# A change to a kernel

A Trainium2 kernel in raw Bass for eight cores. Each change is traced through the code before it is run; then its result is given, and at the end why.

## The inputs

From the reference program:

~~~python
D_MODEL = 1024
BATCH = 8
SEQ = 2048
DEPTH = 2
DEC_BATCH = 32
DEC_SEQ = 8
PAST_LEN = 8192
PAGE_SIZE = 128
N_A_LAYERS = DEPTH // 2
N_B_LAYERS = DEPTH - N_A_LAYERS
EPS = 1e-6
FFN_DIM = 2688
GLA_HEADS = 4
GLA_DK = D_MODEL // 2 // GLA_HEADS
GLA_DV = D_MODEL // GLA_HEADS
GLA_RANK = 16
GLA_TAU = 16.0
GLA_CHUNK = 64
GLA_QK = GLA_HEADS * GLA_DK
GLA_V = GLA_HEADS * GLA_DV
GLA_IN = 2 * GLA_QK + GLA_V + GLA_RANK + GLA_V
HEAD_DIM = 64
N_KV_HEADS = 4
HEADS_PER_GROUP = 4
DIL_GROUPS = ((128, 1), (512, 4), (2048, 16))
N_GROUPS = len(DIL_GROUPS)
N_Q_HEADS = N_GROUPS * HEADS_PER_GROUP
MAX_WINDOW = max(w for w, _ in DIL_GROUPS)
Q_BLOCK = 128
ROPE_THETA = 10000.0
kernel_name = 'yoco_gla_dilated_window_decoder_step'
def setup_inputs(seed: int = 0) -> dict:
    key = jax.random.key(seed)
    ks = jax.random.split(key, 19)
    def nrm(k, shape, scale):
        return jax.random.normal(k, shape, jnp.float32) * scale
    win_len = min(MAX_WINDOW, PAST_LEN)
    return {
        'x_prompt': nrm(ks[0], (BATCH, SEQ, D_MODEL), 1.0),
        'x_sample': nrm(ks[1], (DEC_BATCH, DEC_SEQ, D_MODEL), 1.0),
        'state_gla': nrm(ks[2], (N_A_LAYERS, DEC_BATCH, GLA_HEADS, GLA_DK, GLA_DV), 0.5),
        'cache_k_win': nrm(ks[3], (DEC_BATCH, win_len, N_KV_HEADS, HEAD_DIM), 1.0),
        'cache_v_win': nrm(ks[4], (DEC_BATCH, win_len, N_KV_HEADS, HEAD_DIM), 1.0),
        'norm_gains': 1.0 + nrm(ks[5], (DEPTH, 3, D_MODEL), 0.05),
        'ffn_w_in': nrm(ks[6], (DEPTH, 2, D_MODEL, 2 * FFN_DIM), D_MODEL ** -0.5),
        'ffn_w_out': nrm(ks[7], (DEPTH, 2, FFN_DIM, D_MODEL), FFN_DIM ** -0.5),
        'gla_w_in': nrm(ks[8], (N_A_LAYERS, D_MODEL, GLA_IN), D_MODEL ** -0.5),
        'gla_w_gate2': nrm(ks[9], (N_A_LAYERS, GLA_RANK, GLA_QK), GLA_RANK ** -0.5),
        'gla_b_gate': 2.0 + nrm(ks[10], (N_A_LAYERS, GLA_QK), 0.5),
        'gla_out_norm': 1.0 + nrm(ks[11], (N_A_LAYERS, GLA_DV), 0.05),
        'gla_w_out': nrm(ks[12], (N_A_LAYERS, GLA_V, D_MODEL), GLA_V ** -0.5),
        'kv_norm': 1.0 + nrm(ks[13], (D_MODEL,), 0.05),
        'kv_w': nrm(ks[14], (D_MODEL, 2 * N_KV_HEADS * HEAD_DIM), D_MODEL ** -0.5),
        'k_norm': 1.0 + nrm(ks[15], (HEAD_DIM,), 0.05),
        'attn_w_q': nrm(ks[16], (N_B_LAYERS, D_MODEL, N_Q_HEADS * HEAD_DIM), D_MODEL ** -0.5),
        'q_norm': 1.0 + nrm(ks[17], (N_B_LAYERS, HEAD_DIM), 0.05),
        'attn_w_out': nrm(ks[18], (N_B_LAYERS, N_Q_HEADS * HEAD_DIM, D_MODEL), (N_Q_HEADS * HEAD_DIM) ** -0.5),
    }
~~~

## The kernel

This version passes the check below. Parts that the changes do not touch are left out, as marked.

~~~python
import numpy as np
import concourse.bass as bass
import concourse.mybir as mybir
from concourse.bass_utils import run_bass_kernel_spmd
F32 = mybir.dt.float32
BF16 = mybir.dt.bfloat16
AF = mybir.ActivationFunctionType
ALU = mybir.AluOpType
AX = mybir.AxisListType
PE, ACT, DVE, PL, SP = ENGS = ("pe", "act", "dve", "pool", "sp")
EPS = 1e-6
QSC = float(128 ** -0.5)
NF = 21
NV0 = 10
# ... lines 15 to 20 stand in the diff
B_ONE, B_ID, B_BD, B_RM, B_M2, B_MG2, B_MS, B_SMK, B_MN, B_SC, B_END = 0, 128, 256, 384, 512, 1024, 1152, 1184, 1208, 1304, 1816
A_SQ, A_G, A_SCS, A_END = 0, 4, 68, 196
GCOL = {"f0": 0, "gla": 8, "f1": 16, "kv": 48, "f2": 24, "q": 32, "f3": 40}
FORM = ("f0", "f1", "f2", "f3")
NORM = {"f0": 0, "gla": 1, "f1": 2, "kv": 3, "f2": 3, "q": 4, "f3": 5}
AFTER = (1, 3, 4, 6)
def every(start, n, step=1):
    return slice(start, start + (n - 1) * step + 1, step)
def width(t):
    return 32 if t == SMP else 512
def c_act(n):
    return 0.19 + n * 0.00084
def c_dve(n, rate=1):
    return 0.16 + n / (960.0 * rate)
def c_mm(count, n):
    return count * max(n / 2400.0 + 0.0026, 0.0265)
class Plan:
    DMA_BW = 315e3
    DMA_LAT = 3.2
# ... lines 40 to 43 left out
    def __init__(self):
        self.order = {e: [] for e in ENGS}
        self.value = {}
        self.count = {}
        self.end = {}
        self.on = {}
# ... lines 50 to 54 left out
    def ready(self, eng, after, idle=True):
        t = self.free[eng] if idle else 0.0
        for a in after:
            if a in self.end and not (eng == PE and self.on[a] == PE):
                t = max(t, self.end[a])
        return t
    def place(self, step):
        eng, name, cost, after, nbytes, shape, sem = step
        t0 = self.ready(eng, after)
# ... lines 64 to 68 left out
        if nbytes:
            self.dma_free = max(self.dma_free, t0 + cost) + nbytes / self.DMA_BW
            end = self.dma_free + self.DMA_LAT
        else:
            end = t0 + cost + (0.25 if eng == PE else 0.12)
        self.order[eng].append(name)
        self.count[sem] = self.count.get(sem, 0) + (16 if nbytes else 1)
        self.value[name] = (sem, self.count[sem])
        self.end[name] = end
        self.on[name] = eng
    def spawn(self, gen, rank, base=None):
        self.seq += 1
        self.live.append([rank, self.seq, gen, None, None, base or (lambda: 0), None])
    def urgency(self, th):
        eng, _, _, after, _, shape, _ = th[3]
        rank = th[0] + th[5]()
        if eng == PE and shape != FULL:
            if shape == self.shape:
                rank -= 50
            elif sum(t[3] is not None and t[3][5] == shape and self.ready(PE, t[3][3]) <= self.free[PE] for t in self.live) < 2 \
                    and self.free[PE] < self.ready(PE, after):
                rank += 100
        if eng in (ACT, DVE):
            return (self.ready(eng, after, False) + self.FAVOUR * rank, th[1])
        return (-1e9 + rank, th[1])
    def begin(self, th):
        eng, _, _, after, _, _, _ = th[3]
        t = self.ready(eng, after)
        if eng == PE and th[5]() == -20:
            for a in after:
                if a[0] == "w":
                    t = max(t, self.end[a] + self.ROOM)
        return t
    def run(self):
        while self.live:
            self.live.sort(key=lambda h: (h[0] + h[5](), h[1]))
            moved = False
            for th in list(self.live):
                while th[3] is None:
                    if th[4] is not None:
# ... lines 109 to 121 left out
                    else:
                        eng, name, cost, after, nbytes, shape, sem, own = item
                        if own and th[6] is not None:
                            after = after + [th[6]]
                        th[3] = (eng, name, cost, after, nbytes, shape, sem)
            cands = [(self.begin(th), th) for th in self.live if th[3] is not None]
# ... lines 128 to 136 left out
def do(eng, name, cost, after=(), nbytes=0, shape=FULL, sem=None, own=True):
    return (eng, name, cost, list(after), nbytes, shape, sem or SEM_OF[name[0]], own)
def need(cond):
    return ("need", cond)
class Stock:
# ... lines 142 to 144 left out
        self.at, self.before = {}, {}
    def time(self, i):
        return max([self.plan.end[a] for a in self.by[i]], default=0.0)
    def get(self, user, n=1, cls=None, limit=99):
        def take():
# ... lines 150 to 152 left out
            for _ in range(n):
                i = min(self.idle, key=lambda i: (self.time(i), i))
                self.idle.remove(i)
                got.append(i)
            self.held[cls] = self.held.get(cls, 0) + n
            self.at[user] = got
            self.before[user] = [a for i in got for a in self.by[i]]
            return True
        yield need(take)
        return self.at[user]
    def put(self, i, by, cls=None):
        self.by[i] = tuple(by)
        self.idle.append(i)
        self.held[cls] -= 1
class Unit:
    def __init__(self, src, n, users, uid):
        self.src, self.n, self.left, self.uid = src, n, users, uid
# ... lines 170 to 175 stand in the diff
for sem_, kinds_ in {
    "pe_norm": "ns nb n0", "pe_ffn_in": "fa fg fu f4", "pe_ffn_out": "fo", "pe_gate": "lr ga", "pe_gla_v": "gv", "pe_gla_qk": "gq kt",
    "pe_rec": "ra rk ro", "pe_gla_r": "gr e3", "pe_gla_o": "go", "pe_kv": "kk kvv", "pe_rope": "p4 p5", "pe_q": "qq",
    "pe_scores": "as xs", "pe_pv": "ap xp", "pe_oproj": "op", "pe_smp": "h6 so ss",
    "act_sq": "sq", "act_rs": "r1 r2", "act_ffn": "s1 s2 s3 h1 h2 h3", "act_gate": "gl g1 g2 g3 g4", "act_copy": "vca kca",
    "act_rec": "sb rc uf", "act_r": "z1 z2 z3 e1 e4 e5", "act_rope": "p1 p2 p6 p8 pb vf", "act_exp": "ax xe", "act_on": "ao xo", "act_n": "n1 n2",
    "act_smp": "sc sx wm",
    "dve_sq": "sqd sa", "dve_h": "ha", "dve_ffn": "m1 m2 h4 h5 h7", "dve_x": "ev", "dve_gate": "gs gd q1 q2", "dve_copy": "vcd kcd dk",
    "dve_rec": "rm ru", "dve_r": "z4 z5 z6 e2", "dve_rope": "p3 p7 p9 pa vg", "dve_mask": "am xm", "dve_z": "az xz", "dve_q": "nq",
    "dve_smp": "sk su", "dve_once": "one neg zv qs", "pool_once": "zk zu zs zd", "pool_z": "zz",
}.items():
    for kind_ in kinds_.split():
        SEM_OF[kind_] = sem_
class Memory:
    def __init__(self, nc):
        def din(name, shape):
            return nc.dram_tensor(name, list(shape), F32, kind="ExternalInput").ap()
        def dout(name, shape):
            return nc.dram_tensor(name, list(shape), F32, kind="ExternalOutput").ap()
# ... lines 195 to 197 left out
        self.st_in = din("st", [16, 128, 256])
        self.ck = din("ck", [4, 128, 3328])
        self.cv = din("cv", [4, 128, 3328])
        self.wfi = din("wfi", [4 * NF, 128, 2048])
        self.wfo = din("wfo", [32, 128, 2688])
        self.wgl = din("wgl", [16, 128, 2048])
        self.wlr = din("wlr", [128, 256])
        self.gg2 = din("gg2", [128, 512])
        self.wkv = din("wkv", [2, 128, 2048])
        self.wqd = din("wqd", [3, 128, 2048])
        self.wod = din("wod", [4, 128, 1536])
        self.cbd = din("cbd", [128, B_END])
        self.cfd = din("cfd", [128, A_END])
        self.rpd = din("rpd", [4, 2, 128, 512])
        self.rsd = din("rsd", [128, 64])
        self.y_p = dout("y_p", [4, 128, 4096])
        self.y_s = dout("y_s", [128, 256])
        self.stp_o = dout("stp", [4, 128, 256])
        self.sts_o = dout("sts", [16, 128, 256])
        self.kp_o = dout("kp", [2, 128, 2048])
# ... lines 218 to 223 stand in the diff
        self.SM = A("SM", [128, 8], F32)
        self.WLR = A("WLR", [128, 8, 32], BF16)
        self.WG2 = A("WG2", [128, 512], BF16)
        self.U = A("U", [128, 4, 256], F32)
        self.Sbf = A("Sbf", [128, 4, 256], BF16)
        self.KT = A("KT", [128, 2, 2048], BF16)
        self.Vg0 = A("Vg0", [128, NV0, 256], BF16)
        self.Vg1 = A("Vg1", [128, 3, 4, 256], BF16)
        self.Vg2 = A("Vg2", [128, 16, 256], BF16)
        PST = nc.alloc_psum_tensor("pst", [128, 8, 512], F32)
        self.PS = [PST[:, b, :] for b in range(8)]
        xb = [A("x%d" % i, [128, 8, 512], F32) for i in range(2)]
        hb = [A("h%d" % i, [128, 8, 512], BF16) for i in range(2)]
        rb = [A("r%d" % i, [128, 11264], BF16) for i in range(2)]
        pb = A("pb", [128, NPB, 512], F32)
# ... lines 239 to 256 left out
        self.prod = [r[:, 0:NF * width(t)].rearrange("p (j n) -> p j n", j=NF) for t, r in enumerate(self.R)]
        self.cell = [r[:, 0:8192].rearrange("p (h c w) -> p h c w", h=4, c=4) for r in self.R[:4]]
        self.of = [r[:, 0:8192].bitcast(F32).rearrange("p (h c f w) -> p h c f w", h=4, c=4, f=2) for r in self.R[:4]]
# ... lines 260 to 264 left out
        self.Z = [r[:, 9216:11264].bitcast(F32).rearrange("p (c n) -> p c n", c=2) for r in self.R[:4]] \
            + [rsb[:, 768:896].bitcast(F32).rearrange("p (c n) -> p c n", c=2)]
        self.P = [[hb[t % 2][:, 2 * k:2 * k + 2, :].rearrange("p a n -> p (a n)") for k in range(4)] for t in range(4)]
        KA, KB = self.KT[:, 0, 512:2048], self.KT[:, 1, 512:2048]
        self.s_qT = KB[:, 0:128].rearrange("p (h n) -> p h n", h=4)
        self.s_kT = KB[:, 128:256].rearrange("p (h n) -> p h n", h=4)
        self.s_kd = KB[:, 256:384].rearrange("p (h n) -> p h n", h=4)
        self.s_vv = KA[:, 0:1024]
        self.s_ktok = KA[0:32, 1024:1536].rearrange("p (h w) -> p h w", h=4)
        self.s_kms = KB[:, 384:896].rearrange("p (h w) -> p h w", h=4)
        self.s_am = KB[:, 896:1024].rearrange("p (h w) -> p h w", h=4)
        self.s_glr = KB[:, 1024:1056]
        self.s_oT = rsb[:, 0:512].bitcast(F32).rearrange("p (m n) -> p m n", m=8)
        self.s_uT = rsb[:, 512:768].rearrange("p (m n) -> p m n", m=8)
        self.s_vf = rsb[0:32, 0:512].bitcast(F32)
        self.s_q = rsb[:, 0:384].rearrange("p (c h n) -> p c h n", c=6, h=2)
# ... lines 281 to 291 stand in the diff
                add("fi%d" % f, j, M.wfi[f * NF + j], 2048)
            for m in range(8):
                add("fo%d" % f, m, M.wfo[f * 8 + m], 2688)
                if (t, f) == (3, 3) and m % 2 == 0:
                    order[0].append(order[1].pop())
        ffn(0)
        for gi, kind in enumerate(("v", "qk", "r", "o")):
            for i in range(4):
                add(kind, i, M.wgl[gi * 4 + i], 2048)
            if t == 0 and kind == "qk":
                for s in range(4):
                    add("S0", s, M.st_in[s * 4:(s + 1) * 4].rearrange("h p d -> p h d"), 2048, 1)
                    add("S0b", s, None, 1024, 1)
        ffn(1)
        for i in range(2):
            add("kv", i, M.wkv[i], 2048)
        ffn(2)
        for i in range(3):
            add("wq", i, M.wqd[i], 2048)
        if t == 0:
            for s in range(4):
                add("ck", s, M.ck[s], 3328, 1)
                add("cv", s, M.cv[s], 3328, 1)
        for i in range(4):
            add("wo", i, M.wod[i], 1536)
        ffn(3)
    return units, order
def sq_of(t, n, m):
    return ("sqd" if (t, n) == (0, 0) and m % 2 else "sq", t, n, m)
def prod_of(t, f, j):
    return ("h7", f, j // 4 * 4) if t == SMP and f and j < NF - 1 else ("m2", t, f, j)
def gate_of(t, f, j):
    if t == SMP:
        return ("fu", t, f, j), ("fu", t, f, j)
    return (("fa", t, f, 7), ("fa", t, f, 7)) if j == 0 else (("fg", t, f, j), ("fu", t, f, j))
class Work(Plan):
# ... lines 328 to 333 stand in the diff
        self.flips = 0
        self.engine_of = {}
        self.stored = [0] * 4
    def did(self, *name):
        return name in self.end
    def rank(self, t):
        if t == SMP:
            return lambda: -20
        if t % 2:
            return lambda: 10
        return lambda: 0 if self.prog[0] - self.prog[1] <= 2048 * LEADS[t // 2][self.stage[t]] else 20
    def stock(self, t):
        return self.spool if t == SMP else self.pool
    def either(self):
        self.flips ^= 1
        return ACT if self.flips else DVE
    def use(self, t, kind, i):
        u = self.units[(0 if t == SMP else t, kind, i)]
        yield need(lambda: u.ready)
        if t != SMP:
            self.prog[t % 2] += u.n
        return u
    def leave(self, u, *names):
        u.ends.extend(names)
        u.left -= 1
    def weights(self, ring):
        live, off = [], 0
        yield need(lambda: self.did("x", 0, 3))
        for k, u in enumerate(self.lists[ring]):
            if off + u.n > RING or u.uid[1] == "ck":
                off = 0
# ... lines 365 to 371 stand in the diff
            u.over = [o for _, _, o in over]
            t, kind, i = u.uid
            u.gates = []
            if kind == "fi0" and t == 0 and i < 2:
                u.gates = [("x", 0, (1, 3)[i])]
            elif kind == "fi0" and t == 1 and i < 4:
                ahead = self.units[(0, "fi0", (14, 16, 18, 20)[i])]
                yield need(lambda: ahead.ready)
# ... lines 380 to 392 stand in the diff
            after = []
            if prev is not None:
                after = [("y", prev, m) for m in (2 * q, 2 * q + 1)]
                yield need(lambda: all(a in self.end for a in after))
            if t == SMP:
                yield need(lambda: self.did("c0"))
            if t == 1:
                u = self.units[(0, "fi0", (5, 7, 9, 11)[q])]
                yield need(lambda: u.ready)
                after = [u.name]
            yield do(ACT if t == 0 and q % 2 else SP, ("x", t, q), 0.1, after, width(t) * 1024, sem="x%s_%d" % ("s" if t == SMP else t % 2, q))
        if t == 0:
            self.spawn(self.squares(t, range(0, 8, 2)), -1, self.rank(t))
            self.spawn(self.squares(t, range(1, 8, 2)), -1, self.rank(t))
        else:
            if t == SMP:
# ... lines 409 to 414 left out
    def square(self, t, n, m):
        w = width(t)
        src = ("x", t, 0 if t == SMP else m // 2) if n == 0 else ("ev", t, n, m)
        sq = sq_of(t, n, m)
        yield do(DVE if sq[0] == "sqd" else ACT, sq, c_dve(w) if sq[0] == "sqd" else c_act(w), [src], own=False)
# ... lines 420 to 427 left out
    def factor(self, t, n):
        w = width(t)
        if (t, n) == (0, 0):
# ... lines 431 to 433 left out
            for m in range(8):
                yield need(lambda: sq_of(0, 0, m) in self.end)
# ... lines 436 to 450 left out
    def apply(self, t, s, free=True):
# ... lines 452 to 459 left out
        self.spawn(go(), -2, self.rank(t))
# ... lines 461 to 463 left out
    def ffn(self, t, f):
        n, s = width(t), FORM[f]
        pool = self.stock(t)
        def post(j):
            g, up = gate_of(t, f, j)
            yield from pool.get(("ffn", t, f, j), 1, (t % 2, "ffn"), 4)
            key = ("fi", t, f, j)
# ... lines 471 to 494 left out
        if four:
            for j in range(0, NF - 1, 4):
                us = []
                for z in range(4):
                    us.append((yield from self.use(t, "fi%d" % f, j + z)))
# ... lines 500 to 504 left out
                self.spawn(post4(j), -3, self.rank(t))
        for j in ([NF - 1] if four else range(NF)):
            u = yield from self.use(t, "fi%d" % f, j)
            key = ("fi", t, f, j)
# ... lines 509 to 520 left out
            self.spawn(post(j), -3, self.rank(t))
        yield need(lambda: all(prod_of(t, f, j) in self.end for j in range(14)))
        for m in range(8):
            u = yield from self.use(t, "fo%d" % f, m)
            key = ("fo", t, f, m)
            yield from self.banks.get(key)
            for q in range(3):
                js = range(7 * q, 7 * q + 7)
                yield need(lambda: all(prod_of(t, f, j) in self.end for j in js))
                yield do(PE, ("fo", t, f, m, q), c_mm(7, n), [prod_of(t, f, j) for j in js] + [u.name] + self.banks.before[key])
            self.leave(u, ("fo", t, f, m, 2))
            self.spawn(self.add_fo(t, f, m), -4, self.rank(t))
    def add_fo(self, t, f, m):
        n = AFTER[f]
        yield do(DVE, ("ev", t, n, m), c_dve(width(t)), [("fo", t, f, m, 2)])
        self.banks.put(self.banks.at[("fo", t, f, m)][0], [("ev", t, n, m)])
        if n == 6:
            yield do(SP, ("y", t, m), 0.1, [], width(t) * 512, sem="y%s_%d" % ("s" if t == SMP else t % 2, m))
# ... lines 539 to 544 left out
    def lowrank(self, t):
        yield from self.banks.get(("lr", t))
        for q in range(2):
            yield need(lambda: all(self.did("ha", t, "gla", kt) for kt in range(4 * q, 4 * q + 4)))
            yield do(PE, ("lr", t, q), 0.02 + c_mm(1, width(t)), [("ha", t, "gla", 4 * q + 3)] + self.banks.before[("lr", t)], shape=QCOLS)
    def gla(self, t):
# ... lines 551 to 568 left out
        self.spawn(gate(), -5, self.rank(t))
# ... lines 570 to 574 left out
        for hp in range(2):
# ... lines 576 to 579 left out
            for c in range(4):
# ... lines 581 to 583 left out
                self.spawn(vpost(hp, c, self.either()), -3, self.rank(t))
# ... lines 585 to 602 left out
        for hd in range(4):
            u = yield from self.use(t, "qk", hd)
# ... lines 605 to 609 left out
            self.spawn(qkpost(hd), -4, self.rank(t))
            if hd % 2:
                self.spawn(self.recur(t, hd // 2), -5, self.rank(t))
# ... lines 613 to 639 left out
        self.spawn(squares_out(), -5, self.rank(t))
        for hd in range(4):
            u = yield from self.use(t, "r", hd)
            for f in range(2):
# ... lines 644 to 646 left out
                self.spawn(rpost(hd, f), -4, self.rank(t))
            self.leave(u, ("gr", t, hd, 1))
        yield need(lambda: all(self.did("z6", t, m // 2, m % 2) for m in range(8)))
        for q in range(4):
            u = yield from self.use(t, "o", q)
            for z in range(2):
# ... lines 653 to 655 left out
                self.spawn(self.add_lin(t, 2, 2 * q + z, key), -4, self.rank(t))
            self.leave(u, ("go", t, q, 1))
    def recur(self, t, hp):
# ... lines 659 to 661 left out
        yield need(lambda: all(("k", t, hd) in self.engine_of and self.engine_of["k", t, hd] in self.end for hd in hs))
        for c in range(4):
            yield need(lambda: ("v", t, hp, c) in self.engine_of and self.engine_of["v", t, hp, c] in self.end)
# ... lines 665 to 677 left out
        if t == 3:
            yield do(ACT, ("uf", hp), 2 * c_act(256))
            yield do(SP, ("st", hp), 0.1, [], 262144, sem="stp%d" % hp)
    def gla_s(self):
# ... lines 682 to 708 left out
        for hd in range(4):
            u = yield from self.use(t, "qk", hd)
# ... lines 711 to 727 left out
        for s in range(4):
# ... lines 729 to 740 left out
            yield do(SP, ("sd", s), 0.1, [], 524288, sem="sts%d" % s)
            self.leave(us, ("sd", s), ("sc", s))
# ... lines 743 to 764 left out
        for q in range(4):
            u = yield from self.use(t, "o", q)
            for z in range(2):
# ... lines 768 to 770 left out
                self.spawn(self.add_lin(t, 2, 2 * q + z, key), -4, self.rank(t))
            self.leave(u, ("go", t, q, 1))
    def tables(self, t, which):
# ... lines 774 to 776 left out
        for z in range(2):
            yield do(SP, ("tb", t, which, z), 0.1, self.pool.before[("tab", t, which)], 262144, sem="tab%d%d" % (t % 2, z))
    def rotate(self, t, w, bank, b, limit, write):
# ... lines 780 to 785 left out
        yield do(DVE, ("p3", t, w), c_dve(n), [("tb", t, which, 0)])
# ... lines 787 to 792 left out
        yield do(DVE, ("p7", t, w), c_dve(n), [("p5", t, w), ("tb", t, which, 1)])
# ... lines 794 to 800 left out
        pool.put(a, [("pb", t, w), ("ko", t, w)] if w < 2 else [("pa", t, w)], (t % 2, "rope"))
# ... lines 802 to 807 left out
    def kv(self, t):
        n, bk = width(t), self.banks
        left = [2]
        def kpost(w):
            def write():
# ... lines 813 to 815 left out
                yield do(SP, ("ko", t, w), 0.1, [], n * 512, sem="ko%s%d" % ("s" if t == SMP else t % 2, w))
            yield from self.rotate(t, w, ("kk", t, 7), bk.at[("kk", t)][w], 3, write)
            left[0] -= 1
            if left[0] == 0:
                self.give_tables(t, 0, (0, 1))
        u = yield from self.use(t, "kv", 0)
        yield from bk.get(("kk", t), 2)
        for kt in range(8):
            yield need(lambda: self.did("ha", t, "kv", kt))
            yield do(PE, ("kk", t, kt), c_mm(2, n), [("ha", t, "kv", kt), u.name] + bk.before[("kk", t)])
        for w in range(2):
            self.spawn(kpost(w), -4, self.rank(t))
        self.leave(u, ("kk", t, 7))
        u = yield from self.use(t, "kv", 1)
        for bp in range(1 if t == SMP else 2):
            yield from bk.get(("kvv", t, bp))
            yield do(PE, ("kvv", t, bp), c_mm(8 if t == SMP else 16, 256), [u.name] + bk.before[("kvv", t, bp)])
            self.spawn(self.vpost(t, bp), -4, self.rank(t))
        self.leave(u, ("kvv", t, bp))
    def vpost(self, t, bp):
        bk, n = self.banks, width(t)
        if t == SMP:
# ... lines 838 to 840 left out
            yield do(SP, ("vo", t, bp), 0.1, [("vf", t, bp)], 32768, sem="vs", own=False)
# ... lines 842 to 846 left out
        yield do(SP, ("vo", t, bp), 0.1, [("vf", t, bp)], 262144, sem="vo%d%d" % (t % 2, bp), own=False)
        self.pool.put(self.pool.at[("vf", t, bp)][0], [("vo", t, bp)], (t % 2, "vf"))
        self.stored[t] += 1
        if self.stored[t] == 2:
            yield do(PL, ("v1", t), 1.0, [("vo", t, 0), ("vo", t, 1)], 524288, sem="vg1%d" % (t % 2))
            yield do(PL, ("v2", t), 1.0, [("vo", t, 0), ("vo", t, 1)], 524288, sem="vg2%d" % (t % 2))
    def queries(self, t):
        n, bk = width(t), self.banks
        left = [6]
        def qpost(w):
# ... lines 857 to 860 left out
            left[0] -= 1
            if left[0] == 0:
                self.give_tables(t, 1, range(2, 8))
        if t == SMP:
            yield do(DVE, ("qs",), 0.2, [("fo", t, 2, 7, 2)])
        for q in range(3):
            u = yield from self.use(t, "wq", q)
# ... lines 868 to 871 left out
            for z in range(2):
                self.spawn(qpost(2 + 2 * q + z), -4, self.rank(t))
            self.leave(u, ("qq", t, q, 7))
    def attention(self, t):
        bk = self.banks
        yield do(PL, ("zz", t), 2.0, [("fo", t, 2, 7, 2)])
        left = [12]
        def worker(slot):
            for i in range(slot, 12, 4):
# ... lines 881 to 897 left out
                left[0] -= 1
        yield need(lambda: self.did("v2", t) and self.did("pb", t, 0) and self.did("pb", t, 1))
        for s in range(4):
            self.spawn(worker(s), -5 + 0.1 * s, self.rank(t))
        yield need(lambda: left[0] == 0)
# ... lines 903 to 910 left out
    def project(self, t):
        n, bk = width(t), self.banks
        for q in range(4):
            u = yield from self.use(t, "wo", q)
            for z in range(2):
# ... lines 916 to 918 left out
                self.spawn(self.add_lin(t, 5, 2 * q + z, key), -4, self.rank(t))
            self.leave(u, ("op", t, q, 1))
    def attention_s(self):
        t, bk = SMP, self.banks
        for s in range(4):
            uk, uv = (yield from self.use(t, "ck", s)), (yield from self.use(t, "cv", s))
            if s == 0:
                yield need(lambda: all(self.did("pa", t, w) for w in range(8)) and self.did("pb", t, 0) and self.did("pb", t, 1))
# ... lines 927 to 939 left out
    def tile(self, t):
        yield from self.load_x(t)
        yield need(lambda: self.did("c0"))
        yield from self.norm(t, "f0")
        yield from self.ffn(t, 0)
        yield need(lambda: self.did("c4"))
# ... lines 946 to 954 left out
        self.apply(t, "kv", False)
        yield from self.kv(t)
# ... lines 957 to 968 left out
    def prologue(self):
        def landed(j):
            u = self.units[(0, "fi0", j)]
            return need(lambda: u.ready)
        yield do(DVE, ("one",), 0.2)
        yield do(ACT, ("wm",), 1.5)
        yield need(lambda: self.did("x", 0, 3))
        yield do(SP, ("c0",), 0.1, [], A_END * 512, sem="c0")
        yield do(PL, ("zk",), 2.4)
        yield do(PL, ("zu",), 2.0)
        yield do(PL, ("zs",), 1.0)
        yield do(PL, ("zd",), 0.2)
        yield landed(16)
        yield do(PL, ("c1",), 1.0, [], (B_END - B_ID) * 512, sem="c1")
        yield landed(18)
        yield do(PL, ("c2",), 1.0, [], 262144, sem="c2")
        yield do(PL, ("c3",), 1.0, [], 131072, sem="c3")
        yield do(SP, ("c4",), 0.1, [], 32768, sem="c4")
        yield do(DVE, ("neg",), 0.1)
        yield do(DVE, ("zv",), 0.4)
# ... lines 989 to 994 stand in the diff
        self.run()
        return self
class Waits:
    def __init__(self, e):
        self.e, self.seen = e, {}
    def wait_ge(self, sem, value):
        if self.seen.get(sem.name, 0) < value:
            self.seen[sem.name] = value
            self.e.wait_ge(sem, value)
def counters(nc, W):
    sems = {s: nc.alloc_semaphore(s) for s in W.count}
    dmas = {W.value[n][0] for n in W.order[SP] + [n for e in ENGS for n in W.order[e] if n[0] in ("x", "w", "v1", "v2", "c1", "c2", "c3")]}
    def D(*name):
        s, v = W.value[name]
        return sems[s], v
    def I(*name):
        s, _ = W.value[name]
        return sems[s], 16 if s in dmas else 1
    return sems, D, I
def tensor_program(e, M, W, D, I):
    w = Waits(e)
    PS, bank, before = M.PS, W.banks.at, W.banks.before
# ... lines 1017 to 1019 left out
    def unit(t, kind, i):
        u = W.units[(0 if t == SMP else t, kind, i)]
# ... lines 1022 to 1024 left out
    def mm(out, pairs, start=True, stop=True):
        last = len(pairs) - 1
        for i, (l, r) in enumerate(pairs):
            ins = e.matmul(out, lhsT=l, rhs=r, start=(start and i == 0), stop=(stop and i == last))
        return ins
    def nb(k):
        if k == 0:
            w.wait_ge(*D("one"))
        for _ in range((72, 12, 46)[k]):
# ... lines 1034 to 1047 left out
    def halves(t, f, j):
        bs = bank["fi", t, f, j]
        return (PS[bs[0]], PS[bs[1]]) if t != SMP else (PS[bs[0]][:, 0:32], PS[bs[0]][:, 32:64])
    def fa(t, f, kt):
        v = unit(t, "fi%d" % f, 0).rearrange("p (kt c) -> p kt c", kt=8)
        if kt == 0:
            free(("fi", t, f, 0))
        w.wait_ge(*D("ha", t, FORM[f], kt))
        for z, out in enumerate(halves(t, f, 0)):
            ins = mm(out, [(v[:, kt, z * 128:(z + 1) * 128], M.h[t][:, kt, :])], kt == 0, kt == 7)
        ins.then_inc(*I("fa", t, f, kt))
    def fg(t, f, j, z=0):
        v = unit(t, "fi%d" % f, j).rearrange("p (kt c) -> p kt c", kt=8)
        if z == 0:
            free(("fi", t, f, j))
# ... lines 1063 to 1066 left out
    def f4(f, j):
        vs = [unit(SMP, "fi%d" % f, j + z).rearrange("p (kt c) -> p kt c", kt=8) for z in range(4)]
# ... lines 1069 to 1081 left out
    def fo(t, f, m, q):
        v = unit(t, "fo%d" % f, m).rearrange("p (kt c) -> p kt c", kt=NF)
        if q == 0:
            free(("fo", t, f, m))
# ... lines 1086 to 1088 left out
        mm(PS[bank["fo", t, f, m][0]][:, 0:width(t)], [(v[:, j, :], M.prod[t][:, j, :]) for j in js], q == 0, q == 2).then_inc(*I("fo", t, f, m, q))
# ... lines 1090 to 1121 left out
    def gq(t, hd, z):
        v = unit(t, "qk", hd).rearrange("p (kt c) -> p kt c", kt=8)
# ... lines 1124 to 1165 left out
    def ro(t, hp, c):
# ... lines 1167 to 1170 left out
        elif t:
# ... lines 1172 to 1236 left out
    def kk(t, kt):
        v = unit(t, "kv", 0).rearrange("p (kt c) -> p kt c", kt=8)
        if kt == 0:
            free(("kk", t))
        w.wait_ge(*D("ha", t, "kv", kt))
        for z, b in enumerate(bank["kk", t]):
            ins = mm(PS[b][:, 0:width(t)], [(v[:, kt, z * 128:(z + 1) * 128], M.h[t][:, kt, :])], kt == 0, kt == 7)
        ins.then_inc(*I("kk", t, kt))
    def kvv(t, bp):
        v = unit(t, "kv", 1).rearrange("p (kt c) -> p kt c", kt=8)
# ... lines 1247 to 1269 left out
    def qq(t, q, kt):
        v = unit(t, "wq", q).rearrange("p (kt c) -> p kt c", kt=8)
# ... lines 1272 to 1274 left out
        for z, b in enumerate(bank["qq", t, q]):
# ... lines 1276 to 1285 left out
    def scores(t, i):
# ... lines 1287 to 1293 left out
        if g < 2:
            for bi, (k0, st, _) in enumerate(key_blocks(t, i)):
                for jj in range(2):
                    for hp in range(2):
                        ins = e.matmul(PS[bs[hp]][:, bi * 256 + jj * 128:bi * 256 + jj * 128 + 128],
                                       lhsT=M.KT[hp * 64:hp * 64 + 64, jj, every(k0, 128, st)],
# ... lines 1300 to 1310 left out
    def pv(t, i):
# ... lines 1312 to 1318 left out
        elif g == 1:
# ... lines 1320 to 1322 left out
        if g < 2:
# ... lines 1324 to 1326 left out
            for bi, (_, _, V) in enumerate(kbs):
# ... lines 1328 to 1370 left out
    def xp(s):
# ... lines 1372 to 1380 left out
        first = True
        for (blk, g, qs) in M.s_blocks:
            for jj in range(2):
                e.matmul(ov[:, :, jj, g, qs], lhsT=V3[:, blk, jj * 128:(jj + 1) * 128], rhs=P4[:, :, jj, g, qs],
                         start=first, stop=False, skip_group_check=True)
                first = False
# ... lines 1387 to 1391 left out
    def op(t, q, z):
        v = unit(t, "wo", q).rearrange("p (kt c) -> p kt c", kt=6)
# ... lines 1394 to 1397 left out
    kinds = {"nb": nb, "n0": n0, "ns": ns, "fa": fa, "fg": fg, "fu": fu, "f4": f4, "h6": h6, "fo": fo, "lr": lr, "ga": ga, "gv": gv, "gq": gq,
             "kt": kt, "ra": ra, "rk": rk, "ro": ro, "so": so, "ss": ss, "e3": e3, "gr": gr, "go": go, "kk": kk, "kvv": kvv, "p4": p4, "p5": p5,
             "qq": qq, "as": scores, "ap": pv, "xs": xs, "xp": xp, "op": op}
    for name in W.order[PE]:
        kinds[name[0]](*name[1:])
def scalar_program(e, M, W, D, I):
# ... lines 1404 to 1434 left out
    def s1(t, f, j):
        vacant(t, ("ffn", t, f, j))
        w.wait_ge(*D(*gate_of(t, f, j)[0]))
        act(buf(t, ("ffn", t, f, j)), PS[bank["fi", t, f, j][0]][:, 0:width(t)], AF.Exp, -1.0).then_inc(*I("s1", t, f, j))
# ... lines 1439 to 1458 left out
    def gl(t):
        w.wait_ge(*D("lr", t, 1))
        if t == SMP:
            w.wait_ge(*D("zk"))
            e.copy(out=M.s_glr, in_=PS[bank["lr", t][0]][:, 0:32]).then_inc(*I("gl", t))
        else:
            vacant(t, ("glr", t))
            e.copy(out=buf(t, ("glr", t))[:, 0:256].bitcast(BF16), in_=PS[bank["lr", t][0]]).then_inc(*I("gl", t))
# ... lines 1467 to 1490 left out
    def vca(t, hp, c):
        w.wait_ge(*D("gv", t, hp, c, 1))
        p = PS[bank["gv", t, hp, c][0]]
        if t == SMP:
            w.wait_ge(*D("zk"))
            ins = e.copy(out=M.s_vv[0:32, hp * 512:(hp + 1) * 512], in_=p[0:32, :])
        else:
            ins = e.copy(out=M.cell[t][:, 2 * hp:2 * hp + 2, c, 256:512], in_=p.rearrange("p (a w) -> p a w", a=2))
        ins.then_inc(*I("vca", t, hp, c))
    def kca(t, hd):
        w.wait_ge(*D("kt", t, hd))
        e.copy(out=M.ktok[t][:, hd, :, :], in_=PS[bank["kt", t, hd][0]].bitcast(BF16)[:, 0:512].rearrange("p (c w) -> p c w", c=4)).then_inc(*I("kca", t, hd))
# ... lines 1503 to 1508 left out
        ins.then_inc(*I("sb", t, hp, c))
    def rc(t, hp, c):
        w.wait_ge(*D("ro", t, hp, c))
        e.copy(out=M.of[t][:, 2 * hp:2 * hp + 2, c, :, :].rearrange("p a f w -> p a (f w)"),
               in_=PS[bank["ro", t, hp, c][0]].rearrange("p (a w) -> p a w", a=2)).then_inc(*I("rc", t, hp, c))
    def uf(hp):
        w.wait_ge(*D("ru", 3, hp, 3))
        for hd in (2 * hp, 2 * hp + 1):
            ins = e.mul(M.U[:, hd, :], M.U[:, hd, :], M.dec[3][:, hd, 3:4])
        ins.then_inc(*I("uf", hp))
    def sc(s):
        us, ub = W.units[(0, "S0", s)], W.units[(0, "S0b", s)]
        w.wait_ge(*D(*us.name))
        for o in ub.over:
            if o.name:
# ... lines 1524 to 1529 stand in the diff
        e.copy(out=M.s_oT[:, :, s * 8:s * 8 + 8], in_=PS[bank["so", s][0]][:, 0:64].rearrange("p (m n) -> p m n", m=8)).then_inc(*I("sx", s))
    s_sq = M.spb[:, 8:10, :].rearrange("p a n -> p (a n)").bitcast(BF16)
    def e1(t, k):
        if t == SMP:
            for s in range(4):
                w.wait_ge(*D("sx", s))
            if k:
                w.wait_ge(*D("e3", t, 0))
            act(s_sq.rearrange("p (h n) -> p h n", h=4), M.s_oT[:, k::2, :], AF.Square, 1.0 / 16).then_inc(*I("e1", t, k))
        else:
            vacant(t, ("sqo", t, k))
            w.wait_ge(*D("rc", t, k // 2, 3))
            act(buf(t, ("sqo", t, k)).bitcast(BF16), M.of[t][:, k].rearrange("p c f w -> p (c f w)"), AF.Square, 1.0 / 16).then_inc(*I("e1", t, k))
    def e4(t, hd=None):
        if t == SMP:
# ... lines 1545 to 1589 left out
    def p2(t, r):
        n = width(t)
        w.wait_ge(*D("c0"))
# ... lines 1593 to 1601 left out
    def pb(t, r):
# ... lines 1603 to 1610 left out
        e.copy(out=dst, in_=buf(t, ("rope", t, r), 1)).then_inc(*I("pb", t, r))
    def vf(t, bp):
        w.wait_ge(*D("kvv", t, bp))
        if t == SMP:
            ins = e.copy(out=M.s_vf, in_=PS[bank["kvv", t, bp][0]][0:32, 0:256])
        else:
            vacant(t, ("vf", t, bp))
            ins = e.copy(out=buf(t, ("vf", t, bp)), in_=PS[bank["kvv", t, bp][0]])
# ... lines 1619 to 1631 left out
    def ao(t, i):
        w.wait_ge(*D("ap", t, i))
        p = PS[bank["ap", t, i][0]]
        if i < 8:
            cols = every(128 * i, 128) if i < 4 else every(i - 4, 128, 4)
            g = i // 4
            ins = e.copy(out=M.On[t][:, 2 * g:2 * g + 2, cols], in_=p[:, 0:256].rearrange("p (a w) -> p a w", a=2))
        else:
            o = p[:, 0:256].rearrange("p (a r w) -> p a r w", a=2, r=4)
            for jj in range(2):
                ins = e.copy(out=M.On[t][:, 4 + jj, :].rearrange("p (i r) -> p r i", r=16)[:, 4 * (i - 8):4 * (i - 8) + 4, :], in_=o[:, jj])
# ... lines 1643 to 1657 left out
    def xo(s):
# ... lines 1659 to 1661 left out
        for hp in range(2):
            rows = slice(64 * hp, 64 * hp + 64)
            ins = e.copy(out=On[rows, :, :, 8 * s:8 * s + 8], in_=ov[rows, hp])
        ins.then_inc(*I("xo", s))
    kinds = {"wm": wm, "x": x, "sq": sq, "r1": r1, "r2": r2, "s1": s1, "s2": s2, "s3": s3, "h1": h1, "h2": h2, "h3": h3, "gl": gl, "g1": g1, "g2": g2,
             "g3": g3, "g4": g4, "vca": vca, "kca": kca, "sb": sb, "rc": rc, "uf": uf, "sc": sc, "sx": sx, "e1": e1, "e4": e4, "e5": e5, "z1": z1,
             "z2": z2, "z3": z3, "p1": p1, "p2": p2, "p6": p6, "p8": p8, "pb": pb, "vf": vf, "ax": ax, "ao": ao, "n1": n1, "n2": n2, "xe": xe, "xo": xo}
    for name in W.order[ACT]:
        kinds[name[0]](*name[1:])
def vector_program(e, M, W, D, I):
# ... lines 1672 to 1684 left out
    def neg():
        w.wait_ge(*D("c0"))
# ... lines 1687 to 1699 left out
    def ha(t, s, m):
        w.wait_ge(*D("c0"))
# ... lines 1702 to 1706 left out
    def m1(t, f, j):
        w.wait_ge(*D("s3", t, f, j))
        b = buf(t, ("ffn", t, f, j))
        tt(b, b, PS[bank["fi", t, f, j][0]][:, 0:width(t)], ALU.mult).then_inc(*I("m1", t, f, j))
    def m2(t, f, j):
        w.wait_ge(*D("m1", t, f, j))
        w.wait_ge(*D(*gate_of(t, f, j)[1]))
        up = PS[bank["fi", t, f, j][0]][:, 32:64] if t == SMP else PS[bank["fi", t, f, j][1]]
# ... lines 1715 to 1722 left out
    def h7(f, j):
        w.wait_ge(*D("h6", f, j))
        if f == 2:
            w.wait_ge(*D("vo", SMP, 0))
        e.tensor_copy(out=M.prod[SMP][:, j:j + 4, :].rearrange("p a n -> p (a n)"), in_=PS[bank["h6", f, j][0]].bitcast(BF16)[:, 0:128]).then_inc(*I("h7", f, j))
    def ev(t, n, m):
        n_ = width(t)
        if n in AFTER:
            f = AFTER.index(n)
            w.wait_ge(*D("fo", t, f, m, 2))
            ins = stt(M.x[t][:, m, :], PS[bank["fo", t, f, m][0]][:, 0:n_], 0.5, M.x[t][:, m, :], ALU.mult, ALU.add)
# ... lines 1734 to 1740 left out
    def gs(t, hd):
        w.wait_ge(*D("g2", t, hd))
        if t == SMP:
            w.wait_ge(*D("c0"))
# ... lines 1745 to 1809 left out
    def ru(t, hp, c):
# ... lines 1811 to 1815 left out
        elif t:
# ... lines 1817 to 1830 left out
    def su(s, hp):
        w.wait_ge(*D("ss", s, hp))
        w.wait_ge(*D("sc", s))
        S0 = W.units[(0, "S0", s)].ap.bitcast(F32).rearrange("p (h w) -> p h w", h=4)
# ... lines 1835 to 1870 left out
    def table(t, r, z):
        if t == SMP:
            w.wait_ge(*D("c4"))
            return M.stabs[:, z * 32:(z + 1) * 32]
        w.wait_ge(*D("tb", t, int(r > 1), z))
        return M.pb[W.pool.at["tab", t, int(r > 1)][z]]
    def p3(t, r):
        w.wait_ge(*D("c0"))
# ... lines 1879 to 1968 left out
    def qs():
        w.wait_ge(*D("fo", SMP, 2, 7, 2))
        e.memset(M.R[SMP][:, 0:384], 0.0).then_inc(*I("qs"))
    kinds = {"one": one, "neg": neg, "zv": zv, "qs": qs, "sqd": sqd, "sa": sa, "ha": ha, "m1": m1, "m2": m2, "h4": h4, "h5": h5, "h7": h7, "ev": ev, "gs": gs, "gd": gd,
             "q1": q1, "q2": q2, "dk": dk, "vcd": vcd, "kcd": kcd, "rm": rm, "ru": ru, "sk": sk, "su": su, "e2": e2, "z4": z4, "z5": z5, "z6": z6,
             "p3": p3, "p7": p7, "p9": p9, "pa": pa, "vg": vg, "am": am, "az": az, "nq": nq, "xm": xm, "xz": xz}
    for name in W.order[DVE]:
        kinds[name[0]](*name[1:])
def gpsimd_program(e, M, W, D, I):
    w = Waits(e)
    def weights(ring, k):
        u = [u for u in W.lists[ring] if u.name == ("w", ring, k)][0]
        for name in u.gates:
            w.wait_ge(*D(*name))
        for o in u.over:
            if o.name:
# ... lines 1985 to 1990 stand in the diff
        e.memset(M.KT[:, :, 512:2048], 0.0).then_inc(*I("zk"))
    def zu():
        e.memset(M.U[:], 0.0).then_inc(*I("zu"))
    def zs():
        e.memset(M.Sbf[:], 0.0).then_inc(*I("zs"))
    def zd():
        e.memset(M.dec[1][:], 1.0).then_inc(*I("zd"))
    def c1():
        e.dma_start(out=M.CB[:, B_ID:], in_=M.cbd[:, B_ID:]).then_inc(*I("c1"))
    def c2():
        e.dma_start(out=M.WG2[:], in_=M.gg2[:, :]).then_inc(*I("c2"))
    def c3():
        e.dma_start(out=M.WLR[:].rearrange("p a b -> p (a b)"), in_=M.wlr[:, :]).then_inc(*I("c3"))
    def zz(t):
        w.wait_ge(*D("fo", t, 2, 7, 2))
        e.memset(M.Z[t], 0.0).then_inc(*I("zz", t))
    def v1(t):
        for bp in range(2):
            w.wait_ge(*D("vo", t, bp))
        e.dma_start(out=M.Vg1[:, t % 3].rearrange("p r w -> p (r w)"),
                    in_=M.vp_o[t * 512:(t + 1) * 512, :].rearrange("(p r) w -> p (r w)", r=4)).then_inc(*I("v1", t))
    def v2(t):
        for bp in range(2):
            w.wait_ge(*D("vo", t, bp))
        e.dma_start(out=M.Vg2[32 * t:32 * t + 32].rearrange("p r w -> p (r w)"),
                    in_=M.vp_o[t * 512:(t + 1) * 512, :].rearrange("(p r) w -> p (r w)", r=16)).then_inc(*I("v2", t))
    kinds = {"w": weights, "zk": zk, "zu": zu, "zs": zs, "zd": zd, "c1": c1, "c2": c2, "c3": c3, "zz": zz, "v1": v1, "v2": v2}
    for name in W.order[PL]:
        kinds[name[0]](*name[1:])
def sync_program(e, M, W, D, I, sems):
    w = Waits(e)
    def x(t, q):
# ... lines 2023 to 2025 left out
        if t == 1:
            w.wait_ge(*D(*W.units[(0, "fi0", (5, 7, 9, 11)[q])].name))
        elif t > 1:
# ... lines 2029 to 2031 left out
    def c0():
        e.dma_start(out=M.CF[:], in_=M.cfd[:, :]).then_inc(*I("c0"))
    def c4():
        e.dma_start(out=M.stabs[:], in_=M.rsd[:, :]).then_inc(*I("c4"))
    def tb(t, which, z):
# ... lines 2037 to 2039 left out
        e.dma_start(out=M.pb[k], in_=M.rpd[t, z]).then_inc(*I("tb", t, which, z))
    def ko(t, r):
        w.wait_ge(*D("pa", t, r))
        src = M.sp1[W.spool.at["rope", t, r][1]] if t == SMP else M.pb[W.pool.at["rope", t, r][1]]
        dst = M.ks_o[r] if t == SMP else M.kp_o[r][:, t * 512:(t + 1) * 512]
        e.dma_start(out=dst, in_=src).then_inc(*I("ko", t, r))
    def vo(t, bp):
        w.wait_ge(*D("vf", t, bp))
        if t == SMP:
            e.dma_start(out=M.vs_o[:, :], in_=M.s_vf).then_inc(*I("vo", t, bp))
        else:
            B = 4 * t + 2 * bp
            e.dma_start(out=M.vp_o[B * 128:(B + 2) * 128, :].rearrange("(a p) w -> p a w", p=128),
                        in_=M.pb[W.pool.at["vf", t, bp][0]].rearrange("p (a w) -> p a w", a=2)).then_inc(*I("vo", t, bp))
    def st(hp):
        w.wait_ge(*D("uf", hp))
        e.dma_start(out=M.stp_o[2 * hp:2 * hp + 2].rearrange("h p d -> p h d"), in_=M.U[:, 2 * hp:2 * hp + 2, :]).then_inc(*I("st", hp))
    def sd(s):
        for hp in range(2):
            w.wait_ge(*D("su", s, hp))
        S0 = W.units[(0, "S0", s)].ap.bitcast(F32).rearrange("p (h w) -> p h w", h=4)
        e.dma_start(out=M.sts_o[s * 4:(s + 1) * 4].rearrange("h p d -> p h d"), in_=S0).then_inc(*I("sd", s))
    def y(t, m):
        w.wait_ge(*D("ev", t, 6, m))
# ... lines 2064 to 2070 stand in the diff
            for s in ends:
                if not s.startswith("y1"):
                    w.wait_ge(sems[s], W.count[s])
        kinds[name[0]](*name[1:])
    for s in ends:
        w.wait_ge(sems[s], W.count[s])
def build():
    nc = bass.Bass("TRN2", target_bir_lowering=False)
    M = Memory(nc)
    units, order = weight_units(M)
    W = Work(units, order).make()
    for u in units.values():
        u.ap = M.rings[u.ring][:, u.lo:u.hi]
    sems, D, I = counters(nc, W)
    with nc.Block() as block:
        block.tensor(lambda e: tensor_program(e, M, W, D, I))
# ... lines 2087 to 2091 left out
def build_consts():
# ... lines 2093 to 2115 left out
    for s in range(4):
        for g, dil in enumerate((1, 4, 16)):
# ... lines 2118 to 2135 left out
def make_in_maps(inp, ncores=8):
# ... lines 2137 to 2145 left out
    win = f(inp["ffn_w_in"]).reshape(4, 8, 128, 2, NF, 128)
    wfi = win.transpose(0, 4, 2, 1, 3, 5).reshape(4 * NF, 128, 2048)
    wfo = f(inp["ffn_w_out"]).reshape(4, NF, 128, 8, 128).transpose(0, 3, 2, 1, 4).reshape(32, 128, NF * 128)
# ... lines 2149 to 2165 left out
    kvw, wq, wo = f(inp["kv_w"]), f(inp["attn_w_q"])[0], f(inp["attn_w_out"])[0]
    shared = {
        "wfi": f(wfi), "wfo": f(wfo), "wgl": f(wgl), "wlr": f(glw.reshape(128, 256)), "gg2": f(gw2.reshape(128, 512)),
        "wkv": f(np.stack([cols(kvw[:, i * 256:(i + 1) * 256], 8).reshape(128, 2048) for i in range(2)])),
        "wqd": f(np.stack([cols(wq[:, i * 256:(i + 1) * 256], 8).reshape(128, 2048) for i in range(3)])),
        "wod": f(np.stack([cols(wo[:, i * 256:(i + 1) * 256], 6).reshape(128, 1536) for i in range(4)])),
# ... lines 2172 to 2178 left out
    for i in range(ncores):
# ... lines 2180 to 2182 left out
        m["st"] = f(inp["state_gla"][0, 4 * i:4 * i + 4]).reshape(16, 128, 256)
# ... lines 2184 to 2198 left out
    return tuple(np.ascontiguousarray(a.astype(np.float32)) for a in (y_p, y_s, stp, sts, kp, vp, ks, vs))
# ... lines 2200 to 2206 left out
~~~

## The check

Each version is built for the chip and then run in the instruction-level simulator with its race detector on. The run must end, and the outputs must be finite and agree with the reference within bounds. A version can fail by a data race, a semaphore race, a deadlock, NaN or inf, wrong values, a read of memory that it has not written, or a refusal by the build. The simulator fills memory that was never written with NaN and refuses most reads of bytes that still belong to an earlier tile.

## Change 1, to the kernel above

~~~diff
--- before.py
+++ after.py
@@ -15,6 +15,7 @@
 NPB = 11
 RING = 12288
 NWS = 8
+RAMP = 60
 LEADS = ((24,) * 7, (24,) * 7)
 FULL, ROWS, COLS, QCOLS = range(4)
 SMP = 4
@@ -170,6 +171,9 @@
         self.ready = False
         self.ap = None
         self.name = None
+        self.copy = None
+        self.keep = None
+        self.first = None
         self.ends = []
         self.over = []
 SEM_OF = {}
@@ -218,6 +222,9 @@
         self.vp_o = dout("vp", [2048, 256])
         self.ks_o = dout("ks", [2, 128, 32])
         self.vs_o = dout("vs", [32, 256])
+        self.bf = {kind: [nc.dram_tensor("bf_%s%d" % (kind, i), [128, n], BF16).ap() for i in range(count)]
+                   for kind, count, n in [("fi%d" % f, NF, 2048) for f in range(4)] + [("fo%d" % f, 8, 2688) for f in range(4)]
+                   + [(kind, 4, 2048) for kind in ("v", "qk", "r", "o")] + [("kv", 2, 2048), ("wq", 3, 2048), ("wo", 4, 1536)]}
         self.rings = [A("ring%d" % i, [128, RING], BF16) for i in range(2)]
         self.CB = A("CB", [128, B_END], BF16)
         self.CF = A("CF", [128, A_END], F32)
@@ -281,11 +288,18 @@
         self.s_P = rsb[:, 1024:1120]
         self.s_P2 = rsb[:, 1120:1216]
         self.s_blocks = [(0, 0, slice(0, 8))] + [(1 + r, 1, slice(r, 8, 4)) for r in range(4)] + [(5 + r, 2, slice(r, r + 1)) for r in range(8)]
+def keeps(k):
+    return k >= RAMP or k * k // (2 * RAMP) < (k + 1) ** 2 // (2 * RAMP)
 def weight_units(M):
     units, order = {}, [[], []]
     for t in range(4):
         def add(kind, i, src, n, users=0, t=t):
             u = units[(t, kind, i)] = Unit(src, n, users or (1 if t else 2), (t, kind, i))
+            if kind in M.bf:
+                if t == 0:
+                    u.keep = M.bf[kind][i] if keeps(len(order[0])) else None
+                elif units[(0, kind, i)].keep is not None:
+                    u.src, u.first = M.bf[kind][i], units[(0, kind, i)]
             order[t % 2].append(u)
         def ffn(f, t=t):
             for j in range(NF):
@@ -328,6 +342,8 @@
     def __init__(self, units, order):
         super().__init__()
         self.units, self.lists = units, order
+        for u in units.values():
+            u.copy = ("wc",) + u.uid[1:] if u.keep is not None else None
         self.banks, self.pool, self.spool = Stock(self, 8), Stock(self, NPB), Stock(self, 10)
         self.prog = [0, 0]
         self.stage = [0] * 5
@@ -365,7 +381,7 @@
             lo, hi = off, off + u.n
             off = hi
             over = [(a, b, o) for (a, b, o) in live if a < hi and b > lo]
-            yield need(lambda: all(o.left == 0 for _, _, o in over))
+            yield need(lambda: all(o.left == 0 and (o.copy is None or o.copy in self.end) for _, _, o in over))
             live = [x for x in live if x not in over] + [(lo, hi, u)] + [(a, lo, o) for a, b, o in over if a < lo] \
                 + [(hi, b, o) for a, b, o in over if b > hi]
             u.ring, u.lo, u.hi = ring, lo, hi
@@ -380,13 +396,19 @@
                 u.gates = [ahead.name]
             elif kind == "fi0" and t > 1 and 1 <= i <= 5:
                 u.gates = [("x", t, 3)]
+            if u.first is not None:
+                u.gates = u.gates + [u.first.copy]
             yield need(lambda: all(a in self.end for a in u.gates))
             if u.src is None:
                 u.ready = True
                 continue
             u.name = ("w", ring, k)
-            yield do(PL, u.name, 1.0, u.gates + [a for o in u.over for a in o.ends], u.n * 512, sem="w%d_%d" % (ring, k % NWS))
+            yield do(PL, u.name, 1.0, u.gates + [a for o in u.over for a in o.ends + ([o.copy] if o.copy else [])], u.n * (256 if u.first else 512), sem="w%d_%d" % (ring, k % NWS))
             u.ready = True
+    def copies(self):
+        for k, u in enumerate(u for u in self.lists[0] if u.keep is not None):
+            yield need(lambda: u.ready)
+            yield do(SP, u.copy, 0.1, [u.name], u.n * 256, sem="wc%d" % (k % NWS))
     def load_x(self, t):
         prev = t - 2 if t in (2, 3) else None
         for q in range(1 if t == SMP else 4):
@@ -989,6 +1011,7 @@
     def make(self):
         self.spawn(self.weights(0), -30)
         self.spawn(self.weights(1), -29)
+        self.spawn(self.copies(), -28)
         self.spawn(self.prologue(), -25)
         for t in (0, SMP, 1, 2, 3):
             self.spawn(self.tile(t), 0, self.rank(t))
@@ -1524,6 +1547,8 @@
                 w.wait_ge(*D(*o.name))
             for name in o.ends:
                 w.wait_ge(*D(*name))
+            if o.copy:
+                w.wait_ge(*D(*o.copy))
         e.copy(out=ub.ap.rearrange("p (h w) -> p h w", h=4), in_=us.ap.bitcast(F32).rearrange("p (h w) -> p h w", h=4)).then_inc(*I("sc", s))
     def sx(s):
         w.wait_ge(*D("so", s))
@@ -1985,6 +2010,8 @@
                 w.wait_ge(*D(*o.name))
             for name in o.ends:
                 w.wait_ge(*D(*name))
+            if o.copy:
+                w.wait_ge(*D(*o.copy))
         dst = u.ap.bitcast(F32).rearrange("p (h d) -> p h d", h=4) if u.uid[1] == "S0" else u.ap
         e.dma_start(out=dst, in_=u.src).then_inc(*I("w", ring, k))
     def zk():
@@ -2064,7 +2091,11 @@
         n = width(t)
         dst = M.y_s if t == SMP else M.y_p[t]
         e.dma_start(out=dst[:, m * n:(m + 1) * n], in_=M.x[t][:, m, :]).then_inc(*I("y", t, m))
-    kinds = {"x": x, "c0": c0, "c4": c4, "tb": tb, "ko": ko, "vo": vo, "st": st, "sd": sd, "y": y}
+    def wc(kind, i):
+        u = W.units[(0, kind, i)]
+        w.wait_ge(*D(*u.name))
+        e.dma_start(out=u.keep, in_=u.ap).then_inc(*I("wc", kind, i))
+    kinds = {"wc": wc, "x": x, "c0": c0, "c4": c4, "tb": tb, "ko": ko, "vo": vo, "st": st, "sd": sd, "y": y}
     ends = [s for s in W.count if s.startswith(("y0", "y1", "ys", "ko", "vo", "vs", "stp", "sts"))]
     for name in W.order[SP]:
         if name == ("y", 3, 0):
~~~

### Trace

1. The diff, hunk by hunk.
- `RAMP = 60`: a host constant.
- `Unit` gains `copy`, `keep`, `first`, all None.
- `M.bf`: BF16 DRAM tensors `[128, n]`, one per weight unit of a tile (n = 2048, 2688 or 1536).
- `keeps(k)` and `add`: tile 0 units may get `keep`; units of tiles 1 to 3 may get a BF16 `src` and `first`.
- `Work.__init__`: names copies `("wc", kind, i)`.
- `weights`: overwriting a ring range also needs `o.copy`; gates gain `u.first.copy`; the byte estimate is halved.
- `copies()`: new SP DMAs on semaphores `wc0` to `wc7`; `make` spawns it.
- `sc` (ACT) and `weights` (Pool) wait on `o.copy`.
- `sync_program` gains `wc`.

2. Which units are kept? `keeps(len(order[0]))` sees tile 0's index before the append. At k = 0, 0 < 1//120 = 0 is false. At k = 10, 100//120 = 0 and 121//120 = 1, so true. The next are 15, 18 and 21, and every k from 60 on is kept. Indices 37 to 44 are S0/S0b, whose kinds are not in `M.bf`, so `keep` stays None. Tile 0 is built first, so `units[(0, kind, i)]` exists when t > 0. The name sets agree.

3. Shapes and legality. `u.ap = M.rings[u.ring][:, u.lo:u.hi]` is `[128, n]` BF16, and `u.keep` is `[128, n]` BF16 with the same n (fo 2688, wo 1536, the rest 2048). The SP copy has no cast, which matters because the Trainium skill's DMA page makes a cast SWDGE-only. The Pool reload is BF16 to BF16. Rows are contiguous and 128 partitions are outermost, so descriptor counts are small. `dram_tensor` is called without `kind`; whether that default is an internal tensor is not printed, a small residual risk. SBUF does not grow.

4. Does the copy read finished data? `wc` does `w.wait_ge(*D(*u.name))`, the load's full count, before `e.dma_start(out=u.keep, in_=u.ap)`. In the planner, `need(lambda: u.ready)` holds it until the load has been placed. Closed by that wait.

5. Can the ring be overwritten while a copy still reads it? For a loaded unit, Pool waits on every `o.copy` in `u.over`. For S0b there is no load; the writer is `sc` on ACT, and it received the same wait. S0b_0 sits at [0,1024) over v3 at [0,2048), so this addition is used if v3 (index 32) is kept: 32·32//120 = 8, 33·33//120 = 9, so yes. Partially covered units stay in `live` with the same object, so the next overlap waits too. Closed.

6. Can a later tile read `bf` before it is written? `u.gates + [u.first.copy]` is walked by Pool's `for name in u.gates`, and each value is the copy's full 16-multiple. Tile 1 runs on ring 1 beside tile 0 and carries the same gate. A unit whose first was not kept retains its F32 source. Closed.

7. Eight `wc` semaphores serve well over a hundred copies, so can copy k+8 raise the semaphore while copy k is unfinished? The skill's DMA page warns of exactly that: two transfers in flight on one semaphore can satisfy a wait early. SP has no direct wait on copy k. The question is whether the load of kept unit k+8 comes after Pool has waited on copy k.
- Ordinary stretch, six 2048 units per lap: fi2_0 at [0,2048) is overwritten by fi2_6, whose load waits on fi2_0's copy. Pool issues fi2_8 later, and SP waits for that load before copy fi2_8. The chain orders them.
- Early kept units are sparse, so eight kept units span more than a lap.

8. The awkward stretch is tile 0's end, where `u.uid[1] == "ck"` resets `off` to 0 and leaves the ring's top untouched. Offsets by hand:
- fi2_18 to fi2_20 end at 6144.
- fo2_0 [6144,8832), fo2_1 [8832,11520), fo2_2 [0,2688), fo2_3 [2688,5376), fo2_4 [5376,8064), fo2_5 [8064,10752), fo2_6 [0,2688), fo2_7 [2688,5376).
- wq0 [5376,7424), wq1 [7424,9472), wq2 [9472,11520).
- The ck/cv pairs use [0,6656) four times.
- wo0 [6656,8192), wo1 [8192,9728), wo2 [9728,11264), wo3 [0,1536).
- fi3_0 [1536,3584), fi3_1 to 5632, fi3_2 to 7680, fi3_3 to 9728, fi3_4 to 11776, fi3_5 [0,2048).

Pairs eight apart:
- fo2_0 and wq0: fo2_4 waited on fo2_0.
- fo2_3 and wo0: fo2_7 waited.
- fo2_5 and wo2: wq1 waited.
- fo2_6 and wo3: ck0 waited.
- wq1 and fi3_2: wo0 waited.
- wq2 and fi3_3: wo1 reaches 9728 > 9472 and waited.
- wo0 and fi3_4: fi3_2 waited.
- wo3 and fi3_7: fi3_5 waited.
- fi3_0 and fi3_8: fi3_5 ends at 2048 > 1536 and waited.

Every pair is ordered, each time before the later load is issued.

9. Does an S0b break that chain, since only ACT waits there? v3 [0,2048) is also met by S0_1 [1024,3072), and qk2 [6144,8192) by S0_3 [7168,9216), both Pool loads. An S0b is only 1024 wide, so none of these units is hidden under S0b alone. Closed. SP's new waits on `w0_*` inherit the ordering between loads eight apart that Pool's `o.name` and `o.ends` waits give.

10. Deadlock? Each new wait names a step already placed: `o.copy in self.end`, gates in `self.end`, `u.ready`. Queue orders follow placement, so these edges are acyclic. In the planner, ring 0 may need a copy, and `copies()` serves units in ring order, each already loaded. One fragile spot is SP at `("y", 3, 0)`, which waits on whole counts of `ends` except y1. It would hang if a y of tile 2 were placed later. The schedule does shift, but tile 3's even fo3 units were appended to ring 0 after all of tile 2's, and ring 0 holds four 2688 units, so tile 2 is close to finished by then. Possible but unlikely. `ends` does not match "wc", so no new total is waited on there.

11. Remaining names. `("wc", kind, i)` unpacks into `wc(kind, i)`. `dmas` takes every SP name, so `I` returns 16, matching `count`, which adds 16 when nbytes is nonzero. `do` receives `sem=`, so `SEM_OF["wc"]` is never looked up. Eight more semaphores look small against the 256 on the core, of which some are reserved. Each kept copy is waited on by later loads, so none is left running unobserved.

12. Values. The ring already holds weights rounded to BF16, so storing and reloading them is exact. Later tiles multiply by the same bits.

13. Weighing: no certain fault was found. The riskiest new access is the Pool reload of `M.bf`, closed by `u.gates + [u.first.copy]`, and the shared `wc` semaphores, closed by the Pool `o.copy` wait ahead of the load of unit k+8. What remains is the `kind` default and the shifted plan at `("y", 3, 0)`. A pass is forecast.

Verdict before the run: it passes the check (chance of passing: 88 in 100).

### Result

The version passed the check.

## Why change 1 passed

A near version failed with a data race:

~~~text
RaceCondition: Single-core race (core 0)
WRITE(ring0) without proper synchronization with prior op READ(ring0) that updates wc0 to 32, but this WRITE only waited on wc0 >= 16. The prior op is SDMA packets on HWDGE queue of SP (qSPDynamicHW) engines 0,1,2,3,4,5,6,7,8,9,10,11,12,13,14,15 (#17 on engine 0).
Prior Instruction I-27213 :  SP DMACopy out=[dt.bfloat16@bf_v3_set:[[2048, 128], [1, 2048]]] in=[dt.bfloat16@ring0_set:[[12288, 128], [1, 2048]]] queue=qSPDynamicHW mode=Copy oob_is_err=True cce_op=AluOpType.bypass single_packet=False ant_dge_precooked=True  update:S[wc0]+=16
[cut]
~~~

From that version to this one:

~~~diff
--- before.py
+++ after.py
@@ -1548,4 +1548,6 @@
             for name in o.ends:
                 w.wait_ge(*D(*name))
+            if o.copy:
+                w.wait_ge(*D(*o.copy))
         e.copy(out=ub.ap.rearrange("p (h w) -> p h w", h=4), in_=us.ap.bitcast(F32).rearrange("p (h w) -> p h w", h=4)).then_inc(*I("sc", s))
     def sx(s):
~~~

The easiest place to break was the one kind of ring unit that no Pool load fills: `sc` on ACT fills an S0b unit. S0b has `u.src is None`, so the waits added to Pool's `weights` never run for it.

Recounted, `keeps` picks 10, 15, 18, 21, 24, 26, 28, 30, 32. v3 is index 32, the ninth kept copy, so it is on `wc0` with value 32, as the message prints. v3 lies at [0,2048), S0b_0 at [0,1024). The S0_0 load, [10240,12288), misses v3; S0_1, [1024,3072), meets it only later.

So `if o.copy:` with `w.wait_ge(*D(*o.copy))` in `sc` is what orders the write. The near version differs only in lacking it, and on `wc0` its WRITE had waited only for 16. The writer is cut from the message, but the two lines in `sc` are the whole difference, and of the S0b units only S0b_0 lies over v3, so it is `sc(0)`. S0b_1 and S0b_2 lie over unkept qk0 and qk2. S0b_3 lies over kept qk3, but S0_3 overlaps qk3 too, and `sc` waits for that load.

The deciding rule is in the message: a compute engine's write must come behind a wait, its own or one passed on through another engine, that shows the earlier SP DMA's read of those bytes complete. The DMA page agrees that only the full increment shows completion.

The trace in hindsight. The forecast was right. Step 5 decided it: it found that S0b's writer is `sc` on ACT, that S0b_0 covers kept v3, and that the added wait serves this pair. The near version's message names v3's copy and confirms it. Steps 7 to 9 soundly closed the sharing of eight `wc` semaphores; step 8 lists only some pairs. The recounted offsets agree.

One statement is too wide: step 2 says that every k from 60 on is kept. `keeps` is true there, but the ck and cv units, indices 116 to 123, are not in `M.bf` and get no copy. Step 8 rightly counts its pairs without them, so the forecast is not touched.

The pass settles two doubts for the build and simulator: `dram_tensor` without `kind` is accepted (step 3, a guess), and the shifted plan at `("y", 3, 0)` does not hang (step 10, "Possible but unlikely", resting on an unseen schedule). No chip run was made.

To carry over. When a DMA is added that reads a ring buffer, list every engine that overwrites ring ranges, including units with no load of their own, and check that each waits for that DMA's full count, itself or through another engine.
